# A change to a kernel

A Trainium2 kernel in Tile. Each change is traced through the code before it is run; then its result is given, and at the end why.

## The inputs

From the reference program:

~~~python
D_MODEL = 1024
BATCH = 1
SEQ = 512
DEPTH = 1
DEC_BATCH = 8
DEC_SEQ = 4
PAST_LEN = 4096
PAGE_SIZE = 128
D_RNN = D_MODEL
N_LRU_BLOCKS = 8
LRU_BLOCK = D_RNN // N_LRU_BLOCKS
CONV_LRU = 4
LRU_C = 8.0
N_HEADS = 8
N_KV = 2
HEAD_DIM = D_MODEL // N_HEADS
WINDOW = 128
N_BUCKETS = 32
MAX_EXACT = N_BUCKETS // 2
MAX_DISTANCE = 128
D_FF = 4 * D_MODEL
CONV_FF = 3
EPS = 1e-6
Q_COLS = N_HEADS * HEAD_DIM
KV_COLS = N_KV * HEAD_DIM
IN_COLS = D_RNN + Q_COLS + 2 * KV_COLS + 2 * D_MODEL
kernel_name = "hawk_swa_sink_convffn_step"
_drawn_inputs = setup_inputs
def setup_inputs(seed: int = 0) -> dict:
    key = jax.random.key(seed)
    ks = jax.random.split(key, 32)
    nrm = lambda k, shape, s: s * jax.random.normal(k, shape, jnp.float32)
    u = jax.random.uniform(ks[20], (DEPTH, D_RNN), jnp.float32, 0.9, 0.999)
    sa = u ** (1.0 / LRU_C)
    return {
        "x_prompt": nrm(ks[0], (BATCH, SEQ, D_MODEL), 1.0),
        "x_sample": nrm(ks[1], (DEC_BATCH, DEC_SEQ, D_MODEL), 1.0),
        "state_lru_h": nrm(ks[2], (DEPTH, DEC_BATCH, D_RNN), 0.5),
        "state_lru_conv": nrm(ks[3], (DEPTH, DEC_BATCH, CONV_LRU - 1, D_RNN), 1.0),
        "cache_win_k": nrm(ks[4], (DEPTH, DEC_BATCH, WINDOW, N_KV, HEAD_DIM), 1.0),
        "cache_win_v": nrm(ks[5], (DEPTH, DEC_BATCH, WINDOW, N_KV, HEAD_DIM), 1.0),
        "state_ffn_conv": nrm(ks[6], (DEPTH, DEC_BATCH, CONV_FF - 1, 2 * D_FF), 1.0),
        "norm_mix_pre": 1.0 + nrm(ks[7], (DEPTH, D_MODEL), 0.05),
        "norm_mix_post": 1.0 + nrm(ks[8], (DEPTH, D_MODEL), 0.05),
        "norm_ffn_pre": 1.0 + nrm(ks[9], (DEPTH, D_MODEL), 0.05),
        "norm_ffn_post": 1.0 + nrm(ks[10], (DEPTH, D_MODEL), 0.05),
        "w_in": nrm(ks[11], (DEPTH, D_MODEL, IN_COLS), D_MODEL ** -0.5),
        "conv_lru_w": nrm(ks[12], (DEPTH, CONV_LRU, D_RNN), CONV_LRU ** -0.5),
        "conv_lru_b": nrm(ks[13], (DEPTH, D_RNN), 0.01),
        "lru_wr": nrm(ks[14], (DEPTH, N_LRU_BLOCKS, LRU_BLOCK, LRU_BLOCK), LRU_BLOCK ** -0.5),
        "lru_br": nrm(ks[15], (DEPTH, D_RNN), 0.1),
        "lru_wi": nrm(ks[16], (DEPTH, N_LRU_BLOCKS, LRU_BLOCK, LRU_BLOCK), LRU_BLOCK ** -0.5),
        "lru_bi": nrm(ks[17], (DEPTH, D_RNN), 0.1),
        "lru_lambda": jnp.log(sa) - jnp.log1p(-sa),
        "w_lru_o": nrm(ks[18], (DEPTH, D_RNN, D_MODEL), D_RNN ** -0.5),
        "w_attn_o": nrm(ks[19], (DEPTH, Q_COLS, D_MODEL), Q_COLS ** -0.5),
        "w_out": nrm(ks[21], (DEPTH, D_MODEL, D_MODEL), D_MODEL ** -0.5),
        "attn_sink": nrm(ks[22], (DEPTH, N_HEADS), 1.0),
        "rel_bias": nrm(ks[23], (N_BUCKETS, N_HEADS), 0.5),
        "w_up": nrm(ks[24], (DEPTH, D_MODEL, 2 * D_FF), D_MODEL ** -0.5),
        "ffn_conv_w": nrm(ks[25], (DEPTH, CONV_FF, 2 * D_FF), CONV_FF ** -0.5),
        "ffn_conv_b": nrm(ks[26], (DEPTH, 2 * D_FF), 0.01),
        "w_down": nrm(ks[27], (DEPTH, D_FF, D_MODEL), D_FF ** -0.5),
    }
def setup_inputs(seed=0):
    import zlib
    import numpy as np
    out = dict(_drawn_inputs(seed))
    spreads = {}
    factors = {'ffn_conv_b': 6.958}
    for name, (base, spread) in spreads.items():
        noise = np.random.default_rng([zlib.crc32(name.encode()), seed]).standard_normal(out[name].shape)
        drawn = base * np.exp(spread * noise) if base else spread * noise
        out[name] = __import__('jax').numpy.asarray(drawn.astype(out[name].dtype))
    for name, factor in factors.items():
        out[name] = (out[name] * factor).astype(out[name].dtype)
    return out
~~~

## The kernel

This version passes the check below. Parts that the changes do not touch are left out, as marked.

~~~python
import math
from contextlib import ExitStack
import numpy as np
import concourse.bass as bass
import concourse.tile as tile
from concourse import mybir
from concourse.masks import make_identity
from concourse._compat import with_exitstack
F32 = mybir.dt.float32
F32R = mybir.dt.float32r
AF = mybir.ActivationFunctionType
ALU = mybir.AluOpType
AX = mybir.AxisListType
P = 128
D = 1024
KD = D // P
SEQ = 512
DB = 8
DT = 4
NS = DB * DT
NT = SEQ + NS
HALF = ((0, 256), (256, NT))
HALF2 = ((0, 272), (272, NT))
HN = 272
BP = SEQ - HN
NH = 8
NKV = 2
HD = 128
WIN = 128
NBK = 32
# ... lines 31 to 33 left out
NEG = -1.0e30
EPS = 1e-6
SCALE = HD ** -0.5
SKEY = 2 * WIN + NKV * NS
# ... lines 38 to 59 left out
FB = (1.0,)
LASTS = 4
HELD = 5
TY = 1
TX = 4
DNS = 5
LAST_PLACES = {29: ('p3', 'p1', 'a22'), 30: ('p3', 'p1', 'a22'), 31: ('p1', 'a22')}
FIRST = 5
# ... lines 68 to 74 stand in the diff
def _bucket(d):
    n = np.maximum(d, 0)
    nf = np.maximum(n, 1).astype(np.float32)
    large = 16 + (np.log(nf / np.float32(16)) / np.float32(math.log(8.0)) * np.float32(16)).astype(np.int32)
    return np.where(n < 16, n, np.minimum(large, NBK - 1))
def _shape_constants():
    t = np.arange(WIN)
    ohp = np.zeros((NBK, WIN), np.float32)
    ohp[_bucket(WIN - 1 - t), t] = 1.0
    ohs = np.zeros((DT, NBK, SKEY), np.float32)
    msk = np.full((2, DB // 2, NH, DT, SKEY), NEG, np.float32)
    for tq in range(DT):
        for kv in range(NKV):
            hs = slice(4 * kv, 4 * kv + 4)
            for j in range(WIN):
                dd = tq + WIN - j
                if 0 <= dd < WIN:
                    ohs[tq, _bucket(np.array(dd)), kv * WIN + j] = 1.0
                    msk[:, :, hs, tq, kv * WIN + j] = 0.0
            for b in range(DB):
                for tk in range(DT):
                    dd = tq - tk
                    if 0 <= dd < WIN:
                        col = 2 * WIN + kv * NS + b * DT + tk
                        ohs[tq, _bucket(np.array(dd)), col] = 1.0
                        msk[b // 4, b % 4, hs, tq, col] = 0.0
    hsel = np.zeros((NH, DB // 2, NH, DT), np.float32)
    for h in range(NH):
        hsel[h, :, h, :] = 1.0
    return {
        "c_ohp": ohp,
        "c_ohs": ohs.reshape(DT * NBK, SKEY),
        "c_msk": msk.reshape(2, P, SKEY),
        "c_hsel": hsel.reshape(NH, P),
    }
@with_exitstack
def hawk_step(ctx, tc, I, O):
    nc = tc.nc
    act, dve, pool, pe = nc.scalar, nc.vector, nc.gpsimd, nc.tensor
    keep = ctx.enter_context(tc.tile_pool(name="const", bufs=1))
    sp = ctx.enter_context(tc.tile_pool(name="slots", bufs=S_BUFS))
    wp = ctx.enter_context(tc.tile_pool(name="wsplit", bufs=W_BUFS))
    tp = ctx.enter_context(tc.tile_pool(name="temps", bufs=T_BUFS))
    rp = ctx.enter_context(tc.tile_pool(name="raw", bufs=RAW_BUFS))
    smp = ctx.enter_context(tc.tile_pool(name="small", bufs=4))
    psm = ctx.enter_context(tc.tile_pool(name="psm", bufs=3, space=bass.MemoryType.PSUM))
    psx = ctx.enter_context(tc.tile_pool(name="psx", bufs=5, space=bass.MemoryType.PSUM))
# ... lines 122 to 124 left out
    cp = mixer.enter_context(tc.tile_pool(name="mixer_const", bufs=1))
    mixer.enter_context(tc.manual_schedule(engines={act.engine, dve.engine, pool.engine}))
    def S(name, dt=F32):
        return sp.tile([P, SLOT], dt, tag="s", name=name)
    def T(name, dt=F32):
        return tp.tile([P, FLAT + 4], dt, tag="t", name=name)
    def RAW(name):
        return rp.tile([P, D], F32, tag="raw", name=name)
    def PM(name):
        return psm.tile([P, 512], F32, tag="mm", name=name)
    def PX(name):
        return psx.tile([P, 512], F32, tag="aux", name=name)
    def SM(name, shape, tag="sm"):
        return smp.tile(shape, F32, tag=tag, name=name)
    def f32(ap):
        return ap.bitcast(F32)
    def mm(out, l, r, start, stop):
        pe.matmul(out, l, r, start=start, stop=stop)
    def sub(out, a, b):
        dve.tensor_tensor(out=out, in0=a, in1=b, op=ALU.subtract)
    def mul(out, a, b):
        dve.tensor_tensor(out=out, in0=a, in1=b, op=ALU.mult)
    def add(out, a, b):
# ... lines 148 to 154 stand in the diff
    def sides():
        for e in sorted((e for e in side if e[0] <= now[0]), key=lambda e: e[:2]):
            try:
                e[0] = now[0] + (next(e[2]) or 1)
            except StopIteration:
                side.remove(e)
    def tick(target=0, dt=1):
        now[0] += dt
# ... lines 163 to 171 stand in the diff
            f()
        last.clear()
# ... lines 174 to 183 stand in the diff
    def wsrc(key):
        kind = key[0]
        if kind in ("wr", "wi"):
            return I["lru_" + kind][0, 4 * key[1]:4 * key[1] + 4].rearrange("n c d -> c n d")
        w = {"in": w_in, "lo": I["w_lru_o"][0], "ao": I["w_attn_o"][0], "out": I["w_out"][0]}[kind]
        c = key[-1]
        return w[:, c * P:(c + 1) * P].rearrange("(k p) n -> p k n", p=P)
    qkv_order = (16, 18, 8, 9, 10, 11, 17, 19, 12, 13, 14, 15)
    order = [("in", c) for c in qkv_order]
    order += [("in", c) for c in range(8)]
    order += [("in", 28 + c) for c in range(5)] + [("wg", 0)] + [("in", 28 + c) for c in range(5, 8)]
    order += [("ao", c) for c in range(8)] + [("wg", 1)]
    order += [("in", 20 + c) for c in range(8)]
    order += [("lo", c) for c in range(8)]
    order += [("out", c) for c in range(8)]
    wpos = {k: i for i, k in enumerate(order)}
    in_slots = {("out", c) for c in range(3, 8)} | {("in", c) for c in qkv_order[3:FIRST]}
    wraw, wunits, wnext = {}, {}, [0]
    def wname(i):
        return "_".join(str(z) for z in order[i])
    def wload(i):
        key = order[i]
        raw = wraw[i] = rp.tile([P, KD, P], F32, tag="raw", name="raw_" + wname(i))
        if key[0] == "wg":
            for z, nme in enumerate(("lru_wr", "lru_wi")):
                nc.sync.dma_start(out=raw[:, 4 * z:4 * z + 4, :],
                                  in_=I[nme][0, 4 * key[1]:4 * key[1] + 4].rearrange("n c d -> c n d"))
        else:
            nc.sync.dma_start(out=raw, in_=wsrc(key))
    def wclaim(target):
        target = min(target, 2 * len(order))
        for i in range(len(wraw), min(len(order), (target + 1) // 2 + 2)):
            if target:
                wload(i)
# ... lines 218 to 224 stand in the diff
            if order[i] in in_slots:
                t_ = S(f"w{x}{u}_{wname(i)}", F32R)[:, 0:512]
                t_ = t_.rearrange("p (k n) -> p k n", k=4)
            else:
# ... lines 229 to 235 stand in the diff
        (eng or dve).tensor_tensor(out=hl[1], in0=raw, in1=f32(hl[0]), op=ALU.subtract)
    def upto(key, a, look):
        return 2 * (wpos[key] + look) + a + 1
    class Full:
        def __init__(self, name, half=HALF):
            self.name, self.half, self.t = name, half, {}
        def alloc(self, k):
            new = S if k or self.name not in APART else (lambda nm, dt: cp.tile([P, SLOT], dt, name=nm))
            self.t[k] = (new(f"{self.name}H{k}", F32R), new(f"{self.name}L{k}", F32R))
            return self.t[k]
        def get(self, k, a, j):
            lo, hi = self.half[a]
            return self.t[k][j][:, lo:hi]
    class Pairs:
        half = HALF2
        def __init__(self, name):
            self.name, self.t = name, {}
        def get(self, k, a, j):
# ... lines 254 to 259 stand in the diff
            wh, wl = (wunits[2 * wpos[key] + k // 4][j][:, k % 4, :] for j in range(2))
            xh, xl = X.get(k, a, 0), X.get(k, a, 1)
            mm(ps[:, :n], wh, xh, k == 0, False)
            mm(ps[:, :n], wh, xl, False, False)
            mm(ps[:, :n], wl, xh, False, k == KD - 1)
    def step(key, X, a, done, target=None, look=2, quick=False):
        first_ = key == order[0] and a == 0
        ps = first_ps if first_ else PM("pm" + "_".join(str(z) for z in key) + f"_{a}")
        if first_:
            pass
        elif quick:
            mmhalf(ps, key, X, a, range(4))
            now[0] += 0.5
# ... lines 273 to 282 stand in the diff
    TOK = [(i * P, P, xp[i * P:(i + 1) * P, :]) for i in range(4)] + [(SEQ, NS, xs)]
    rows_a = cp.tile([32, P], F32, name="rows_a")
    act.dma_start(out=rows_a[0:8, :], in_=I["norm_mix_pre"].rearrange("o (k p) -> (o k) p", p=P))
    warm = keep.tile([P, 1], F32, name="warm")
    act.activation(warm, epst, AF.Sqrt)
    xt = {}
    def xload(i, halves=(0, 1)):
        t0, n, src = TOK[i]
        for z in halves:
            xt[i, z] = S(f"x{i}_{z}")
            nc.sync.dma_start(out=xt[i, z][:n, 0:512], in_=src[:, 512 * z:512 * z + 512])
    raw0 = wraw[0] = rp.tile([P, KD, P], F32, tag="raw", name="raw_" + wname(0))
    for z in range(2):
        xload(0, (z,))
# ... lines 297 to 310 stand in the diff
        nc.sync.dma_start(out=rows_a[r:r + 8, :], in_=I[nme].rearrange("o (k p) -> (o k) p", p=P))
    pv = keep.tile([P, 96], F32, name="pv")
# ... lines 313 to 319 stand in the diff
    for z in range(KEEP):
        dummy(z)
    G_PRE, G_POST, G_FPRE, G_FPOST, C_W, C_B, C_BR, C_BI, C_LAM = 0, 8, 16, 24, 32, 64, 72, 80, 88
    def newton_rstd(r, v, s_, sq):
        act.activation(s_, sq, AF.Sqrt, scale=1.0 / D, bias=epst)
        dve.tensor_scalar(v, sq, 1.0 / D, EPS, ALU.mult, ALU.add)
        dve.reciprocal(r, s_)
        mul(s_, r, r)
        stt(s_, s_, -0.5, v, ALU.mult, ALU.mult)
        stt(r, s_, 1.5, r, ALU.add, ALU.mult)
    h = Full("h")
    for k in range(KD):
        h.alloc(k)
    ss = cp.tile([P, 4, 5], F32, name="ss")
    dve.memset(ss, 1.0)
    def xsquare(i, z, on_act):
        n = TOK[i][1]
        j_, x_, o_ = T(f"jk{i}_{z}")[:n, 0:512], xt[i, z][:n, 0:512], ss[:n, z, i:i + 1]
        if on_act:
            act.activation(j_, x_, AF.Square, accum_out=o_)
        else:
            dve.scalar_tensor_tensor(out=j_, in0=x_, scalar=1.0, in1=x_, op0=ALU.mult, op1=ALU.mult, accum_out=o_)
    def xsquares(i):
        xsquare(i, 0, True)
        xsquare(i, 1, False)
# ... lines 345 to 351 left out
    def hsplit(k, a, ps):
        g = pv[:, G_PRE + k:G_PRE + k + 1]
        act.activation(h.get(k, a, 0), ps, AF.Copy, scale=g)
        stt(h.get(k, a, 1), ps, g, f32(h.get(k, a, 0)), ALU.mult, ALU.subtract)
    xsquare(0, 0, True)
    xsquare(1, 0, False)
    act.copy(pv[:, 0:8], ps0[:, 0:8])
    u0, u1 = wclaim(2)
    first_ps = PM("pm_first")
    def first_mm(k, i0, i1, start=False, stop=False):
        mm(first_ps[:, :256], wunits[k // 4][i0][:, k % 4, :], h.get(k, 0, i1), start, stop)
    ps_ta = []
    def turn_a(z):
        for kk in (2 * z, 2 * z + 1):
# ... lines 366 to 388 stand in the diff
    def keep_a(k):
        act.copy(xn[k][:, 0:256], ps_ta[k // 2][:, k % 2 * 256:k % 2 * 256 + 256])
    def keep_b(k, ps):
        (dve.tensor_copy if k % 4 > 1 else act.copy)(xn[k][:, 256:NT], ps[:, :288])
    def put_away():
# ... lines 394 to 400 stand in the diff
            ps = PX(f"ps_tb{k}")
            for i in (2, 3, 4):
                t0, n, _ = TOK[i]
                pe.transpose(ps[:, t0 - 256:t0 - 256 + n], xtile(i, k), ident[:n, :n])
# ... lines 405 to 410 stand in the diff
        spans = [(TOK[i][0] - t0, TOK[i][1], i) for i in range(i0, i1)]
        n = spans[-1][0] + spans[-1][1]
        last.append(lambda: xrstd(i0, i1))
        for o, w, i in spans:
# ... lines 415 to 425 stand in the diff
        last.extend(lambda k=k: keep_a(k) for k in range(6))
        yield
        turn_b(range(4))
        last.extend(lambda k=k: keep_a(k) for k in (6, 7))
        yield
        turn_b(range(4, KD))
        last.extend(lambda i=i: xsquares(i) for i in (3, 4))
        yield
        yield from roots(2, 5)
        dve.tensor_scalar(rq, ss[:, 1, 0:4], SCALE, None, ALU.mult)
    rows_b = cp.tile([64, P], F32, name="rows_b")
    nc.sync.dma_start(out=rows_b[0:32, :], in_=I["conv_lru_w"].rearrange("o t (k p) -> (o t k) p", p=P))
    for r, nme in ((32, "conv_lru_b"), (40, "lru_br"), (48, "lru_bi"), (56, "lru_lambda")):
        nc.sync.dma_start(out=rows_b[r:r + 8, :], in_=I[nme].rearrange("o (k p) -> (o k) p", p=P))
    fv = keep.tile([P, 256], F32, name="fv")
    rows_f = cp.tile([P, 2, P], F32, name="rows_f")
    fw = I["ffn_conv_w"].rearrange("o t (k p) -> (o t k) p", p=P)
    nc.sync.dma_start(out=rows_f[:, 0, :], in_=fw[0:128, :])
    nc.sync.dma_start(out=rows_f[0:64, 1, :], in_=fw[128:192, :])
    nc.sync.dma_start(out=rows_f[64:128, 1, :], in_=I["ffn_conv_b"].rearrange("o (k p) -> (o k) p", p=P))
    cc = cp.tile([P, 8], F32, name="cc")
    cneg = cp.tile([P, 8], F32, name="cneg")
    la = cp.tile([P, 8], F32, name="la")
    lz = cp.tile([P, 8], F32, name="lz")
    lz2 = cp.tile([P, 8], F32, name="lz2")
    st_rows = [S(f"st_rows{z}") for z in range(2)]
    for z, t_ in enumerate(st_rows):
        zs = slice(512 * z, 512 * z + 512)
        nc.sync.dma_start(out=t_[0:24, 0:512], in_=I["state_lru_conv"][0, :, :, zs].rearrange("b i d -> (b i) d"))
        nc.sync.dma_start(out=t_[24:32, 0:512], in_=I["state_lru_h"][0, :, zs])
    stT = cp.tile([P, KD, 32], F32, name="stT")
    def params():
        ps = PX("ps_rows")
        pe.transpose(ps[:, 0:32], rows_a[:, :], ident[:32, :32])
        pe.transpose(ps[:, 32:96], rows_b[:, :], ident[:64, :64])
        pe.transpose(ps[:, 128:256], rows_f[:, 0, :], ident)
        pe.transpose(ps[:, 256:384], rows_f[:, 1, :], ident)
        px = PX("ps_st")
        for k in range(KD):
            pe.transpose(px[:, k * 32:(k + 1) * 32], st_rows[k // 4][:32, (k % 4) * P:(k % 4 + 1) * P], ident[:32, :32])
# ... lines 466 to 468 left out
        dve.tensor_copy(stT, px[:, 0:256].rearrange("p (k r) -> p k r", k=KD))
# ... lines 470 to 472 left out
        act.activation(la, la, AF.Exp, scale=-1.0)
# ... lines 474 to 476 left out
        pmul = lambda o, x, y: pool.tensor_tensor(out=o, in0=x, in1=y, op=ALU.mult)
        pmul(lz, lz, la)
        pmul(lz2, lz, lz)
        pool.tensor_scalar(cc, lz2, 1.0 / 17.0, 1.0 / 15.0, ALU.mult, ALU.add)
# ... lines 481 to 484 left out
        pool.tensor_scalar(la, lam, -1.0, 0.0, ALU.mult, ALU.max)
        pool.tensor_scalar(cc, cc, 2.0, None, ALU.mult)
        pool.tensor_tensor(out=cc, in0=cc, in1=la, op=ALU.add)
        pool.tensor_scalar(cneg, cc, -8.0, None, ALU.mult)
        pool.tensor_scalar(cc, cc, 8.0, None, ALU.mult)
        yield
    sinkb = cp.tile([P, NH], F32, name="sinkb")
    nc.sync.dma_start(out=sinkb, in_=I["attn_sink"].partition_broadcast(P))
    sink8 = cp.tile([NH, 1], F32, name="sink8")
    nc.sync.dma_start(out=sink8, in_=I["attn_sink"].rearrange("o h -> h o"))
    hsel = cp.tile([NH, P], F32, name="hsel")
    nc.sync.dma_start(out=hsel, in_=I["c_hsel"])
    sinkr = cp.tile([P, 1], F32, name="sinkr")
    lt = cp.tile([P, DB // 2, NH, DT], F32, name="lt")
    pool.memset(lt, 0.0)
    rel4 = cp.tile([P, NH], F32, name="rel4")
    for t in range(DT):
        nc.sync.dma_start(out=rel4[32 * t:32 * t + 32, :], in_=I["rel_bias"])
    biasS = cp.tile([P, 2, SKEY], F32, name="biasS")
# ... lines 504 to 517 stand in the diff
            for b in range(DB // 2):
                pool.tensor_copy(lt[32 * t:32 * t + 32, b, :, t], rel4[32 * t:32 * t + 32, :])
        ohs = T("ohs")[:, 0:SKEY]
        nc.sync.dma_start(out=ohs, in_=I["c_ohs"])
        mk = []
        for g in range(2):
            m_ = T(f"mk{g}")[:, 0:SKEY]
            nc.sync.dma_start(out=m_, in_=I["c_msk"][g])
            mk.append(m_)
        yield 2
        ps = PX("ps_bs")
        mm(ps[:, 0:SKEY], lt.rearrange("p b h t -> p (b h t)"), ohs, True, True)
        mm(ps[:, 384:385], hsel, sink8, True, True)
# ... lines 531 to 535 left out
    def load_rep(hp):
        r = rscr[2 * hp:2 * hp + 2, :]
        pool.dma_start(out=rrep[hp], in_=bass.AP(r.tensor, r.offset, [[3 * WIN, 2], [0, P], [1, 3 * WIN]]))
    def load_btab(hp):
        bt = S(f"btab{hp}")[:, 0:512].rearrange("p (h j) -> p h j", h=2)
        src = rrep[hp][:, :, :]
        a = bass.AP(src.tensor, src.offset + WIN - 1, [[3 * WIN - 1, P], [3 * WIN * P, 2], [1, 2 * WIN]])
        pool.dma_start(out=bt, in_=a)
        btab[hp] = bt
    def cache_shift():
        for src, dst in (("cache_win_k", "s_win_k"), ("cache_win_v", "s_win_v")):
            act.dma_start(out=O[dst][0, :, 0:WIN - DT, :, :].rearrange("b j k d -> b (j k d)"),
                           in_=I[src][0, :, DT:WIN, :, :].rearrange("b j k d -> b (j k d)"))
        yield
    qs = cp.tile([P, DB, NH, DT], F32, name="qs")
    kn = cp.tile([P, NKV, NS], F32, name="kn")
    vn = cp.tile([P, NKV, NS], F32, name="vn")
    Q, K, V, A = Full("q"), Full("k"), Full("v"), Full("a")
    def split_ps(X, k, a, ps, extra=()):
        n = HALF[a][1] - HALF[a][0]
        act.activation(X.get(k, a, 0), ps[:, :n], AF.Copy)
        for dst, src in extra:
            act.copy(dst, src)
        sub(X.get(k, a, 1), ps[:, :n], f32(X.get(k, a, 0)))
    def scaled(dst, ps, a):
        lo, hi = HALF[a]
        mul(dst, ps[:, :hi - lo], rep[:, lo:hi])
# ... lines 563 to 568 left out
    def k_out(kv, kt):
        px = PX(f"pk{kv}")
        pe.transpose(px[:, 0:P], kt, ident)
# ... lines 572 to 576 left out
    def k_done(kv, a, ps):
        t = T(f"ks{kv}_{a}")
        scaled(t[:, 0:HALF[a][1] - HALF[a][0]], ps, a)
        if a == 0:
            K.alloc(kv)
            last.append(lambda: split_ps(K, kv, a, t))
        else:
            kt = SM(f"klast{kv}", [P, P])
            last.append(lambda: split_ps(K, kv, a, t, [(kn[:, kv, :], t[:, 256:288]), (kt, t[:, 128:256])]))
            start_at(now[0] + 2, k_out(kv, kt))
    vtmp = {}
    def v_tok(kv, v):
        px = PX(f"pv{kv}")
        for n in range(4):
            pe.transpose(px[:, n * P:(n + 1) * P], v[:, n * P:(n + 1) * P], ident)
        yield
        vh, vl = V.alloc(kv)
        act.activation(vh[:, 0:512], px, AF.Copy)
# ... lines 595 to 599 left out
    def v_done(kv, a, ps):
        lo, hi = HALF[a]
        if a == 0:
            vtmp[kv] = T(f"v{kv}")
        v = vtmp[kv]
        scaled(v[:, lo:hi], ps, a)
        if a == 1:
            act.copy(vn[:, kv, :], v[:, SEQ:NT])
            start_at(now[0] + 1, v_tok(kv, v))
    def softmax_a(s3, nh, sink, nm):
        st = SM("st_" + nm, [P, 6, 2], "st")
        mx, ng, sm, dn, ex = (st[:, z, :nh] for z in range(5))
        dve.tensor_reduce(mx, s3, AX.X, ALU.max)
        dve.tensor_tensor(out=mx, in0=mx, in1=sink, op=ALU.max)
        dve.tensor_scalar(ng, mx, -1.0, None, ALU.mult)
        sub(dn, sink, mx)
        for j in range(nh):
            act.activation(s3[:, j, :], s3[:, j, :], AF.Exp, bias=ng[:, j:j + 1], accum_out=sm[:, j:j + 1])
        act.activation(ex, dn, AF.Exp)
        return sm, ex
    def softmax_b(s3, nh, sm, ex):
# ... lines 621 to 627 stand in the diff
            mul(qs[:, :, hd, :], qs[:, :, hd, :], r)
        yield
    pvps = {}
    def attn_unit(hp, n):
        kv, np_ = hp // 2, n // 2
        nk = 1 if n == 0 else 2
        w = nk * P
        k0 = (n + 1) * P - w
        kh, kl = (K.t[kv][j][:, k0:k0 + w] for j in range(2))
        ps = PX(f"psc{hp}_{n}")
        for j in range(2):
            qh, ql = (Q.t[2 * hp + j][z][:, n * P:(n + 1) * P] for z in range(2))
            o = ps[:, j * w:(j + 1) * w]
            mm(o, qh, kh, True, False)
            mm(o, ql, kh, False, False)
            mm(o, qh, kl, False, True)
        yield
        s = T(f"s{hp}_{n}")
        s3 = s[:, 0:2 * w].rearrange("p (h j) -> p h j", h=2)
        stt(s3, ps[:, 0:2 * w].rearrange("p (h j) -> p h j", h=2), rq[:, n:n + 1], btab[hp][:, :, 2 * WIN - w:2 * WIN],
            ALU.mult, ALU.add)
        se = softmax_a(s3, 2, sinkb[:, 2 * hp:2 * hp + 2], f"{hp}_{n}")
        yield
        softmax_b(s3, 2, *se)
        yield
        pt = PX(f"pt{hp}_{n}")
        for ch in range(nk):
            for j in range(2):
                pe.transpose(pt[:, (2 * ch + j) * P:(2 * ch + j + 1) * P], s3[:, j, ch * P:(ch + 1) * P], ident)
        yield
        tH, tL = T(f"tH{hp}_{n}", F32R), T(f"tL{hp}_{n}", F32R)
        act.activation(tH[:, 0:2 * w], pt[:, 0:2 * w], AF.Copy)
        sub(tL[:, 0:2 * w], pt[:, 0:2 * w], f32(tH[:, 0:2 * w]))
        yield
        if n % 2 == 0:
            pvps[hp] = PX(f"pvp{hp}_{np_}")
        pvp = pvps[hp]
        o = pvp[:, (n % 2) * 256:(n % 2 + 1) * 256]
        for ch in range(nk):
            vh, vl = (V.t[kv][z][:, k0 + ch * P:k0 + (ch + 1) * P] for z in range(2))
            th, tl = (x[:, ch * 256:(ch + 1) * 256] for x in (tH, tL))
            mm(o, vh, th, ch == 0, False)
            mm(o, vl, th, False, False)
            mm(o, vh, tl, False, ch == nk - 1)
        if n % 2 == 1:
            yield
            for j in range(2):
                hd = 2 * hp + j
# ... lines 676 to 678 left out
                oh, ol = (A.get(hd, 0, z) if np_ == 0 else A.t[hd][z][:, 256:512] for z in range(2))
                oh, ol = (x.rearrange("p (n q) -> p n q", n=2) for x in (oh, ol))
                act.activation(oh, src, AF.Copy)
                sub(ol, src, f32(oh))
    vnt = cp.tile([NKV * NS, HD], F32, name="vnt")
    pso = [None]
    def sample_rows():
        px = PX("pkn")
        pe.transpose(px[:64, 0:P], kn.rearrange("p k n -> p (k n)"), ident)
        pe.transpose(px[:64, P:2 * P], vn.rearrange("p k n -> p (k n)"), ident)
# ... lines 689 to 692 left out
        for t_, dst in ((knt, "s_win_k"), (vnt, "s_win_v")):
# ... lines 694 to 696 left out
    def sample_attn(g):
# ... lines 698 to 705 left out
        for half in range(2):
# ... lines 707 to 713 left out
        for half in range(2):
            kt = S(f"kcT{g}{half}")
            act.activation(kt[:, 0:512], pxs[half], AF.Copy)
            kcT.append(kt)
        yield
        ps = PX(f"pss{g}")
        qg = qs[:, 4 * g:4 * g + 4, :, :].rearrange("p b h t -> p (b h t)")
        mm(ps[:, 2 * WIN:SKEY], qg, kn.rearrange("p k n -> p (k n)"), True, True)
        for b in range(4):
            mm(ps[32 * b:32 * b + 32, 0:2 * WIN], qs[:, 4 * g + b, :, :].rearrange("p h t -> p (h t)"),
               kcT[b // 2][:, (b % 2) * 256:(b % 2) * 256 + 256], True, True)
        yield
        s = T(f"ss{g}")
        stt(s[:, 0:SKEY], ps[:, 0:SKEY], SCALE, biasS[:, g, :], ALU.mult, ALU.add)
        s3 = s[:, 0:SKEY].rearrange("p (o j) -> p o j", o=1)
        se = softmax_a(s3, 1, sinkr, f"smp{g}")
        yield
        softmax_b(s3, 1, *se)
        yield
        px = PX(f"pst{g}")
        pe.transpose(px[:, 0:P], s[:, 0:P], ident)
        pe.transpose(px[:, P:2 * P], s[:, P:2 * P], ident)
        pe.transpose(px[:64, 2 * P:3 * P], s[:, 2 * P:SKEY], ident)
        yield
        pt = T(f"spt{g}")
        dve.tensor_copy(pt[:, 0:2 * P], px[:, 0:2 * P])
        dve.tensor_copy(pt[:64, 2 * P:3 * P], px[:64, 2 * P:3 * P])
        po = PX(f"pso{g}")
        mm(po[:, 0:HD], pt[:64, 2 * P:3 * P], vnt, True, False)
        for kv in range(NKV):
            for b in range(4):
                mm(po[32 * b:32 * b + 32, 0:HD], pt[:, kv * P + 32 * b:kv * P + 32 * b + 32],
                   vraw[:, b, kv * HD:(kv + 1) * HD], False, kv == NKV - 1)
        yield
        so = T(f"so{g}")[:, 0:HD]
        dve.tensor_copy(so, po[:, 0:HD])
        yield
        px = PX(f"psot{g}")
        pe.transpose(px[:, 0:P], so, ident)
        yield
        ov = px[:, 0:P].rearrange("p (b h t) -> p b h t", b=4, h=NH)
        for hd in range(NH):
            oh, ol = (A.t[hd][z][:, SEQ + 16 * g:SEQ + 16 * g + 16].rearrange("p (b t) -> p b t", b=4)
                      for z in range(2))
            act.activation(oh, ov[:, :, hd, :], AF.Copy)
            sub(ol, ov[:, :, hd, :], f32(oh))
    stage = cp.tile([P, KD, 36], F32, name="stage")
    L = Full("l", HALF2)
    xrt, xc, rg, lt_t = {}, {}, {}, {}
    def xr_done(c, a, ps):
        if a == 0:
            xr = xrt[c] = T(f"xr{c}")
            pool.memset(xr[:, 0:3], 0.0)
            pool.tensor_copy(xr[:, SEQ + 3:SEQ + 3 + 7 * DB].rearrange("p (b i) -> p b i", b=DB)[:, :, 0:3],
                             stT[:, c, 0:24].rearrange("p (b i) -> p b i", b=DB))
            scaled(xr[:, 3:259], ps, 0)
            return
        xr = xrt[c]
        smpv = xr[:, SEQ + 3:SEQ + 3 + 7 * DB].rearrange("p (b i) -> p b i", b=DB)
        mul(xr[:, 259:515], ps[:, 0:256], rep[:, 256:512])
        mul(smpv[:, :, 3:7], ps[:, 256:288].rearrange("p (b t) -> p b t", b=DB),
            rep[:, SEQ:NT].rearrange("p (b t) -> p b t", b=DB))
# ... lines 776 to 782 stand in the diff
        for t in range(1, 4):
            wv = pv[:, C_W + 8 * t + c:C_W + 8 * t + c + 1]
            stt(xc[c][:, 0:FLAT], xr[:, t:t + FLAT], wv, xc[c][:, 0:FLAT], ALU.mult, ALU.add)
        pool.tensor_copy(stage[:, c, 0:3], xr[:, SEQ:SEQ + 3])
        pool.tensor_copy(stage[:, c, 3:27].rearrange("p (b i) -> p b i", b=DB), smpv[:, :, 4:7])
    def gates(c):
        xH, xL = T(f"xcH{c}", F32R), T(f"xcL{c}", F32R)
        act.activation(xH[:, 0:FLAT], xc[c][:, 0:FLAT], AF.Copy)
        sub(xL[:, 0:FLAT], xc[c][:, 0:FLAT], f32(xH[:, 0:FLAT]))
        rg[c] = cp.tile([P, SLOT], F32, name=f"rg{c}") if c < RG_APART else S(f"rg{c}")
        yield
        pss = []
        for z in range(2):
            wh, wl = (wunits[2 * wpos["wg", c // 4] + z][j][:, c % 4, :] for j in range(2))
            for a in range(2):
                f0 = slice(a * (FLAT // 2), (a + 1) * (FLAT // 2))
                ps = PX(f"pg{z}{a}_{c}")
                o = ps[:, :FLAT // 2]
                mm(o, wh, xH[:, f0], True, False)
                mm(o, wh, xL[:, f0], False, False)
                mm(o, wl, xH[:, f0], False, True)
                pss.append(ps)
        yield
        ig = T(f"ig{c}")
        for z, bcol, dst in ((0, C_BR, rg[c]), (1, C_BI, ig)):
# ... lines 808 to 813 stand in the diff
        t1 = lt_t[c] = T(f"lt{c}")[:, 0:FLAT]
        act.activation(r_t := T(f"th{c}")[:, 0:FLAT], r, AF.Tanh, scale=cc[:, c:c + 1])
        act.activation(r, r, AF.Exp, scale=cneg[:, c:c + 1])
        a2 = t1
        pool.tensor_tensor(out=a2, in0=r, in1=r, op=ALU.mult)
        yield
        stt(t1, a2, 1.0, r_t, ALU.add, ALU.mult)
        dve.tensor_scalar(t1, t1, 0.0, None, ALU.max)
        pool.memset(t1[:, 0:1], 1.0)
    def lru_scan(c):
        r, t1, ix = rg[c], lt_t[c], xc[c]
        act.activation(t1, t1, AF.Sqrt)
        pool.tensor_tensor(out=ix[:, 0:FLAT], in0=ix[:, 0:FLAT], in1=t1, op=ALU.mult)
# ... lines 827 to 830 left out
        hs = T(f"hs{c}")
        dve.tensor_tensor_scan(hs[:, 0:FLAT], r[:, 0:FLAT], ix[:, 0:FLAT], 0.0, ALU.mult, ALU.add)
# ... lines 833 to 835 left out
        oh, ol = (x[:, SEQ:NT].rearrange("p (b t) -> p b t", b=DB) for x in (lh, ll))
        act.activation(lh[:, 0:SEQ], hs[:, 0:SEQ], AF.Copy)
        act.activation(oh, hv[:, :, 0:4], AF.Copy)
# ... lines 839 to 842 left out
    def lru_states():
        o_t = rp.tile([36, D], F32, tag="raw", name="lru_rows")
        for hf in range(2):
            px = PX(f"plr{hf}")
            for j in range(4):
                pe.transpose(px[:36, j * P:(j + 1) * P], stage[:, 4 * hf + j, :], ident)
            yield
            dve.tensor_copy(o_t[:, hf * 512:(hf + 1) * 512], px[:36, :])
        pool.dma_start(out=O["p_lru_conv"][0, 0], in_=o_t[0:3, :])
        pool.dma_start(out=O["s_lru_conv"][0].rearrange("b i d -> (b i) d"), in_=o_t[3:27, :])
        pool.dma_start(out=O["p_lru_h"][0], in_=o_t[27:28, :])
        pool.dma_start(out=O["s_lru_h"][0], in_=o_t[28:36, :])
        yield
    def once(f, *args):
        f(*args)
# ... lines 858 to 869 stand in the diff
    start_at(19, sample_rows())
    start_at(SAMPLE[0] - 4, scale_qs())
    for g in range(2):
        start_at(SAMPLE[g] - 3, sample_attn(g))
    for c in range(8):
        start_at(GATES[c], gates(c))
        start_at(EXPS[c], lru_exp(c))
        start_at(SCANS[c], lru_scan(c))
    handlers = {16: (k_done, 0), 17: (k_done, 1), 18: (v_done, 0), 19: (v_done, 1)}
    for hd in range(NH):
# ... lines 880 to 883 left out
    for z, c in enumerate(qkv_order[:FIRST]):
        step(("in", c), h, 0, in_done(c), target=2 * z + 4 if z + 2 <= FIRST else 2 * FIRST)
    for z, c in enumerate(qkv_order[:FIRST]):
        step(("in", c), h, 1, in_done(c), target=2 * FIRST + (0, 2, 4, 6, 6)[z])
    for c in qkv_order[FIRST:]:
# ... lines 889 to 891 left out
        for a in range(2):
            step(("in", c), h, a, lambda a, ps, c=c: xr_done(c, a, ps))
    sg, gl = {}, {}
    def gate_done(dst, c, name, raw):
        def f(a, ps):
            lo, hi = HALF[a]
            if a == 0:
# ... lines 899 to 905 stand in the diff
    for c in range(8):
        raw = 42 + 2 * c < GATES[0] + 1
        for a in range(2):
            step(("in", 28 + c), h, a, gate_done(sg, c, "ga", raw), look=1 if now[0] + 1 >= GATES[0] else 2)
        if raw:
            start_at(GATES[0] + c + 1, once(gate_later, sg, c))
    def ao_done(c):
        def f(a, ps):
            lo, hi = HALF[a]
            mul(sg[c][:, lo:hi], sg[c][:, lo:hi], ps[:, :hi - lo])
        return f
    for c in range(8):
        for a in range(2):
            step(("ao", c), A, a, ao_done(c), look=1 if now[0] + 1 <= GATES[3] + 2 else 2)
    for c in range(8):
        raw = 75 + 2 * c > GATES[7] + 1 and c < 7
        for a in range(2):
            step(("in", 20 + c), h, a, gate_done(gl, c, "gl", raw), look=1 if now[0] + 1 <= GATES[7] + 2 else 2)
        if raw:
            start_at(SCANS[7] + c - 1, once(gate_later, gl, c))
    start_at(now[0] + 8, lru_states())
    x1 = [S(f"x1_{k}") for k in range(KD)]
    def x_again():
        for k in range(KD):
            nc.sync.dma_start(out=x1[k][:, 0:NT], in_=xdram[k])
        yield
    start_at(now[0] + 3, x_again())
    M = Pairs("m")
    def lo_done(c):
        def f(a, ps):
            lo, hi = HALF2[a]
            g = gl[c][:, lo:hi]
            mul(g, g, ps[:, :hi - lo])
            pool.tensor_tensor(out=g, in0=g, in1=sg[c][:, lo:hi], op=ALU.add)
            def split_m():
                act.activation(M.get(c, a, 0), g, AF.Copy)
                sub(M.get(c, a, 1), g, f32(M.get(c, a, 0)))
            late.append(split_m)
# ... lines 944 to 948 left out
    def stats(acc, nch, nm, more=None):
        ps = PX("pst_" + nm)
        for z in range(nch):
            mm(ps[:, z:z + 1], acc[:, z * P:(z + 1) * P], ones[:, 0:1], z == 0, more is None and z == nch - 1)
        for z in range(nch if more is not None else 0):
            mm(ps[:, z:z + 1], more[:, z * P:(z + 1) * P], ones[:, 0:1], False, z == nch - 1)
# ... lines 955 to 958 left out
    def diag(r, n, nm):
        dg = T("dg_" + nm)
        for z in range((n + P - 1) // P):
            w = min(P, n - z * P)
            dve.tensor_scalar(dg[:, z * P:z * P + w], ident[:, :w], r[:, z:z + 1], None, ALU.mult)
        return dg
    def spread(dg, n, nm):
        rep = PX("rep_" + nm)
        mm(rep[:, :n], ones, dg[:, :n], True, True)
# ... lines 968 to 1004 left out
    def norm_chain(a, acc):
# ... lines 1006 to 1008 left out
        with tc.high_priority(offset=HP):
            r = stats(acc, nch, f"m{a}")
            yield YS[a]
            dg = diag(r, n, f"m{a}")
        yield YA[a]
        with tc.high_priority(offset=HP):
            rep = spread(dg, n, f"m{a}")
# ... lines 1016 to 1043 left out
        with tc.high_priority(offset=HP):
            r = stats(acc2, nch, f"f{a}")
            yield YS[a]
            dg = diag(r, n, f"f{a}")
        yield YB[a]
        with tc.high_priority(offset=HP):
            rep = spread(dg, n, f"f{a}")
# ... lines 1051 to 1108 left out
        def f(a, ps):
            lo, hi = HALF2[a]
            n = hi - lo
            act.activation(mt[c][:, lo:hi], ps[:, :n], AF.Copy)
            sq_sum(acc, mt[c][:, lo:hi], n, c == 0, f"wo{a}_{c}")
        return f
    QL = 32 // CH - 1
# ... lines 1116 to 1135 left out
    held = [x for x in halves_ if x[1] == QL - 1 and x[2] >= HELD and x[3] == 0]
# ... lines 1137 to 1144 left out
        if key[0] in "eq":
# ... lines 1146 to 1156 left out
        if key in raws:
# ... lines 1158 to 1172 left out
            raws[key] = raw = rp.tile([P, KD, P], F32, tag="raw", name=nm)
# ... lines 1174 to 1180 left out
        if key[0] in "eq":
# ... lines 1182 to 1202 left out
    def do_high(key):
        src, hl = source(key), []
# ... lines 1205 to 1213 left out
    def do_low(key):
        hl, src = usplit[key]
# ... lines 1216 to 1232 left out
    at, more = [0], [0]
# ... lines 1234 to 1257 left out
    def product(ps, ws, nm, start, stop):
        for k in range(4):
            wh, wl = (ws[j][:, k, :] for j in range(2))
# ... lines 1261 to 1306 left out
    turn, todo = [0], {}
# ... lines 1308 to 1311 left out
    def slot(k=1, lag=1, limit=10 ** 6):
# ... lines 1313 to 1351 left out
        ps, e = pst.setdefault(p_, {}), e_.setdefault(p_, {})
# ... lines 1353 to 1394 left out
    def down(q, c, a, done):
        lo, hi = HALF[a]
        ps = PM(f"pmdn_{q}_{c}_{a}")
        for k in range(CH):
            wh, wl = (usplit["dl", k, c // 4][j][:, c % 4, :] if q == QL else usplit["dn", q, c][j][:, k, :]
# ... lines 1400 to 1406 left out
        def f(a, ps):
            lo, hi = HALF[a]
            if q == 0:
                if a == 0:
                    ft[c] = S(f"ft{c}")
                act.activation(ft[c][:, lo:hi], ps[:, :hi - lo], AF.Copy)
            else:
                add(ft[c][:, lo:hi], ft[c][:, lo:hi], ps[:, :hi - lo])
# ... lines 1415 to 1455 left out
    at[0], s_ = nearly - AHEAD, 0
# ... lines 1457 to 1478 left out
    def finish_b(acc):
        lo, hi = HALF[1]
        n = hi - lo
        dg = diag(stats(acc, 3, "o1", sq7), n, "o1")
        yield FB[0]
        rep = spread(dg, n, "o1")
# ... lines 1485 to 1490 left out
    def rows_t(i):
        t0, nn, _ = TOK[i]
        dst = yp[t0:t0 + nn, :] if i < 4 else ys
# ... lines 1494 to 1503 left out
        def f(a, ps):
            lo, hi = HALF[a]
            n = hi - lo
            f_ = ft[c][:, lo:hi]
            add(f_, f_, ps[:, :n])
            if c < 7:
                sq_sum(acc, f_, n, c == 0, f"ft{a}_{c}")
            else:
                sq_sum(sq7, f_, n, True, "")
# ... lines 1513 to 1522 left out
    def tokens(i, kk):
        ps = PM(f"ptok{i}_{kk}")
        t = slice(i * P, (i + 1) * P)
        for k in range(CH):
            wh, wl = (usplit["dl", k, kk][j].rearrange("p k n -> p (k n)") for j in range(2))
# ... lines 1528 to 1549 left out
    def ends(z):
        ps = PM(f"pend{z}")
        o = ps[:, 0:256]
        for k in range(CH):
            wh, wl = (usplit["dl", k, 1][j].rearrange("p k n -> p (k n)")[:, 256 * z:256 * z + 256]
# ... lines 1555 to 1587 left out
        ps = tokens(i, kk)
# ... lines 1589 to 1632 left out
def kernel(**inputs):
# ... lines 1634 to 1636 left out
    arrays, I, O = {}, {}, {}
    for name in _INS:
        a = np.ascontiguousarray(inputs[name])
        arrays[f"in_{name}_dram"] = a
        I[name] = nc.dram_tensor(f"in_{name}_dram", a.shape, mybir.dt.from_np(a.dtype), kind="ExternalInput").ap()
    for name, a in _shape_constants().items():
        arrays[f"in_{name}_dram"] = a
        I[name] = nc.dram_tensor(f"in_{name}_dram", a.shape, mybir.dt.from_np(a.dtype), kind="ExternalInput").ap()
    for i, (name, shape) in enumerate(_OUTS):
        O[name] = nc.dram_tensor(f"out_{i}_dram", shape, F32, kind="ExternalOutput").ap()
# ... lines 1647 to 1650 left out
~~~

## The check

Each version is built for the chip and then run in the instruction-level simulator with its race detector on. The run must end, and the outputs must be finite and agree with the reference within bounds. A version can fail by a data race, a semaphore race, a deadlock, NaN or inf, wrong values, a read of memory that it has not written, or a refusal by the build. The simulator fills memory that was never written with NaN and refuses most reads of bytes that still belong to an earlier tile. Tile gives a tile its slot at its first write; tiles of one tag take their slots in the order in which the code first writes them, while other ready work may be reordered; a deadlock over slots is found when the kernel is built.

## Change 1, to the kernel above

~~~diff
--- before.py
+++ after.py
@@ -68,7 +68,9 @@
 ATTN = (8, 10, 12, 14, 16, 18, 20, 22, 24, 27, 30, 33, 36, 39, 42, 45)
 SAMPLE = (41, 46)
 WARM = 5
-KEEP = 2
+KEEP = 3
+FILL = 2
+TURNED = 8
 GATES = (51, 53, 55, 57, 73, 74, 75, 76)
 EXPS = (58, 59, 60, 61, 78, 79, 80, 81)
 SCANS = (62, 63, 65, 67, 82, 83, 85, 86)
@@ -148,7 +150,7 @@
         dve.tensor_tensor(out=out, in0=a, in1=b, op=ALU.add)
     def stt(out, a, s_, b, op0, op1):
         dve.scalar_tensor_tensor(out=out, in0=a, scalar=s_, in1=b, op0=op0, op1=op1)
-    side, now, serial, late, last = [], [0], [0], [], []
+    side, now, serial, late, last, mids, after = [], [0], [0], [], [], [], []
     def start_at(t, gen):
         serial[0] += 1
         side.append([t, serial[0], gen])
@@ -163,9 +165,12 @@
         todo = late[:]
         late.clear()
         split = [wsplit_hi(u) for u in wclaim(target)]
-        sides()
-        for f in todo:
+        parts_ = [sides, lambda: [f() for f in todo]]
+        for f in parts_ if now[0] < TURNED else parts_[::-1]:
             f()
+        for f in after:
+            f()
+        after.clear()
         for u in split:
             wsplit_lo(*u)
         for f in last:
@@ -174,10 +179,10 @@
     def flush():
         while side or late:
             tick()
+    ones = keep.tile([P, P], F32, name="ones")
+    pool.memset(ones, 1.0)
     ident = keep.tile([P, P], F32, name="ident")
     make_identity(nc, ident)
-    ones = keep.tile([P, P], F32, name="ones")
-    pool.memset(ones, 1.0)
     epst = keep.tile([P, 1], F32, name="epst")
     pool.memset(epst, EPS)
     w_in, w_up, w_dn = I["w_in"][0], I["w_up"][0], I["w_down"][0]
@@ -218,7 +223,7 @@
         got = list(range(wnext[0], target))
         wnext[0] = max(wnext[0], target)
         return got
-    def wsplit_hi(un):
+    def wsplit_hi(un, eng=None):
         i, u = un // 2, un % 2
         hl = []
         for x in "hl":
@@ -229,7 +234,10 @@
                 t_ = wp.tile([P, 4, P], F32R, tag="w", name=f"w{x}{u}_{wname(i)}")
             hl.append(t_)
         raw = wraw[i][:, 4 * u:4 * u + 4, :]
-        act.activation(hl[0], raw, AF.Copy)
+        if eng is None:
+            act.activation(hl[0], raw, AF.Copy)
+        else:
+            eng.tensor_copy(hl[0], raw)
         wunits[un] = hl
         return raw, hl
     def wsplit_lo(raw, hl, eng=None):
@@ -254,6 +262,17 @@
             if (k // 2, a) not in self.t:
                 self.t[k // 2, a] = [S(f"{self.name}{x}{k // 2}_{a}", F32R) for x in "HL"]
             return self.t[k // 2, a][j][:, (k % 2) * HN:(k % 2 + 1) * HN]
+    def mmhalf_low_last(ps, key, X, a):
+        wh, wl = ([wunits[2 * wpos[key] + k // 4][j][:, k % 4, :] for k in range(KD)] for j in range(2))
+        n = X.half[a][1] - X.half[a][0]
+        for k in range(KD):
+            mm(ps[:, :n], wh[k], X.get(k, a, 0), k == 0, False)
+            mm(ps[:, :n], wh[k], X.get(k, a, 1), False, False)
+        for f in mids:
+            f()
+        mids.clear()
+        for k in range(KD):
+            mm(ps[:, :n], wl[k], X.get(k, a, 0), False, k == KD - 1)
     def mmhalf(ps, key, X, a, ks=range(KD)):
         n = X.half[a][1] - X.half[a][0]
         for k in ks:
@@ -273,10 +292,14 @@
             sides()
             mmhalf(ps, key, X, a, range(4, 8))
             done(a, ps)
+        elif len(wunits) <= 2 * FIRST and a == 0 and key in order[1:3]:
+            mmhalf_low_last(ps, key, X, a)
         else:
             mmhalf(ps, key, X, a)
         tick(upto(key, a, look) if target is None else target, 0.5 if quick else 1)
-        if not quick:
+        if first_:
+            after.append(lambda: mids.insert(1, lambda: done(a, ps)))
+        elif not quick:
             (last if len(wunits) <= 2 * FIRST and a == 0 else late).append(lambda: done(a, ps))
     xp = I["x_prompt"][0]
     xs = I["x_sample"].rearrange("b t d -> (b t) d")
@@ -297,14 +320,14 @@
         xload(1, (z,))
         nc.sync.dma_start(out=raw0[:, 4 * z:4 * z + 4, :], in_=wsrc(order[0])[:, 4 * z:4 * z + 4, :])
     wload(1)
+    relx = cp.tile([NBK, NH], F32, name="relx")
+    nc.sync.dma_start(out=relx, in_=I["rel_bias"])
+    ohp = T("ohp")[:NBK, 0:WIN]
+    nc.sync.dma_start(out=ohp, in_=I["c_ohp"])
     xload(2)
     wload(2)
     xload(3)
     xload(4)
-    relx = cp.tile([NBK, NH], F32, name="relx")
-    nc.sync.dma_start(out=relx, in_=I["rel_bias"])
-    ohp = T("ohp")[:NBK, 0:WIN]
-    nc.sync.dma_start(out=ohp, in_=I["c_ohp"])
     wload(3)
     wload(4)
     for r, nme in ((8, "norm_mix_post"), (16, "norm_ffn_pre"), (24, "norm_ffn_post")):
@@ -313,7 +336,7 @@
     pw = PM("ps_warm")
     ps0 = PX("ps_rows_a0")
     def dummy(z):
-        mm(pw[:, (z % 4) * P:(z % 4 + 1) * P], ones, ident, True, True)
+        mm(pw[:, (z % 4) * P:(z % 4 + 1) * P], ones, ones, True, True)
     for z in range(WARM):
         dummy(z)
     pe.transpose(ps0[:, 0:8], rows_a[0:8, :], ident[0:8, 0:8])
@@ -366,23 +389,29 @@
             ps_ta.append(PX(f"ps_ta{kk}"))
             for q in range(4):
                 pe.transpose(ps_ta[-1][:, q * P:(q + 1) * P], xtile(q % 2, 2 * kk + q // 2), ident)
+    def first_low(z):
+        for k in range(4 * z, 4 * z + 4):
+            first_mm(k, 1, 0, stop=k == KD - 1)
     turn_a(0)
+    for z in range(FILL):
+        dummy(z)
     ks = (0, 2, 1, 3, 4, 6, 5, 7)
     for q, k in enumerate(ks):
-        if q == 4:
-            xsquare(1, 1, False)
-            wsplit_lo(*wsplit_hi(u1), eng=pool)
+        if q in (0, 4):
+            raw, hl = wsplit_hi((u0, u1)[q // 4], eng=dve)
         hsplit(k, 0, ps_ta[k // 2][:, k % 2 * 256:k % 2 * 256 + 256])
-        if q == 0:
-            wsplit_lo(*wsplit_hi(u0), eng=pool)
+        if q in (0, 4):
+            wsplit_lo(raw, hl, eng=pool)
         first_mm(k, 0, 0, start=q == 0)
-        if q:
+        if q not in (0, 4):
             first_mm(ks[q - 1], 0, 1)
-        if q == 2:
+        if q == 3:
+            first_mm(k, 0, 1)
+            first_low(0)
             turn_a(1)
     first_mm(ks[-1], 0, 1)
-    for k in range(KD):
-        first_mm(k, 1, 0, stop=k == KD - 1)
+    first_low(1)
+    xsquare(1, 1, False)
     xn = [S(f"xn{k}") for k in range(KD)]
     xdram = drp.tile([KD, P, NT], F32, name="xdram")
     tb = []
@@ -394,7 +423,7 @@
         for k in range(KD):
             pool.dma_start(out=xdram[k], in_=xn[k][:, 0:NT])
             yield
-    rep = S("rep")
+    rep = cp.tile([P, NT], F32, name="rep")
     rq = cp.tile([P, 4], F32, name="rq")
     def turn_b(ks):
         for k in ks:
@@ -405,6 +434,7 @@
             tb.append(ps)
             last.append(lambda k=k, ps=ps: hsplit(k, 1, ps[:, :288]))
         last.extend(lambda k=k, ps=tb[k]: keep_b(k, ps) for k in ks)
+    ps_ohp = []
     def roots(i0, i1):
         dg = T(f"dg_{i0}")
         t0 = TOK[i0][0]
@@ -415,11 +445,19 @@
             last.append(lambda o=o, w=w, i=i: dve.tensor_scalar(dg[:, o:o + w], ident[:, :w], ss[:, 1, i:i + 1], None,
                                                                 ALU.mult))
         yield
-        ps = PX(f"ps_rep{i0}")
-        mm(ps[:, 0:n], ones, dg[:, 0:n], True, True)
-        act.copy(rep[:, t0:t0 + n], ps[:, 0:n])
+        def spread_roots():
+            ps = PX(f"ps_rep{i0}")
+            mm(ps[:, 0:n], ones, dg[:, 0:n], True, True)
+            if not i0:
+                mm(ps[:NH, 256:256 + WIN], relx, ohp, True, True)
+                ps_ohp.append(ps)
+            act.copy(rep[:, t0:t0 + n], ps[:, 0:n])
+        if i0:
+            spread_roots()
+        else:
+            mids.insert(0, spread_roots)
     def norms():
-        last.append(lambda: xsquare(0, 1, True))
+        xsquare(0, 1, True)
         yield from roots(0, 2)
         last.append(lambda: xsquares(2))
         yield
@@ -504,14 +542,12 @@
     rscr = drp.tile([NH, 3 * WIN], F32, name="rscr")
     rrep = [drp.tile([2, P, 3 * WIN], F32, name=f"rrep{hp}") for hp in range(4)]
     btab = {}
+    rvec = T("rvec")[:NH, 0:3 * WIN]
     def attn_tables():
-        ps = PX("ps_ohp")
-        mm(ps[:NH, 0:WIN], relx, ohp, True, True)
-        rvec = T("rvec")[:NH, 0:3 * WIN]
         pool.memset(rvec, NEG)
         yield
-        dve.tensor_copy(rvec[:, WIN:2 * WIN], ps[:NH, 0:WIN])
-        pool.dma_start(out=rscr, in_=rvec)
+        mids.append(lambda: dve.tensor_copy(rvec[:, WIN:2 * WIN], ps_ohp[0][:NH, 256:256 + WIN]))
+        mids.append(lambda: pool.dma_start(out=rscr, in_=rvec))
         yield
     def sample_tables():
         for t in range(DT):
@@ -621,7 +657,7 @@
         add(sm, sm, ex)
         dve.reciprocal(sm, sm)
         for j in range(nh):
-            dve.tensor_scalar(s3[:, j, :], s3[:, j, :], sm[:, j:j + 1], None, ALU.mult)
+            after.append(lambda j=j: act.activation(s3[:, j, :], s3[:, j, :], AF.Copy, scale=sm[:, j:j + 1]))
     def scale_qs():
         r = rep[:, SEQ:NT].rearrange("p (b t) -> p b t", b=DB)
         for hd in range(NH):
@@ -776,7 +812,7 @@
         xc[c] = S(f"xc{c}")
         act.activation(xc[c][:, 0:FLAT], xr[:, 0:FLAT], AF.Identity, bias=pv[:, C_B + c:C_B + c + 1],
                        scale=pv[:, C_W + c:C_W + c + 1])
-        late.append(lambda: xr_taps(c))
+        after.append(lambda: xr_taps(c))
     def xr_taps(c):
         xr = xrt[c]
         smpv = xr[:, SEQ + 3:SEQ + 3 + 7 * DB].rearrange("p (b i) -> p b i", b=DB)
@@ -808,6 +844,7 @@
             for a in range(2):
                 f0 = slice(a * (FLAT // 2), (a + 1) * (FLAT // 2))
                 act.activation(dst[:, f0], pss[2 * z + a][:, :FLAT // 2], AF.Sigmoid, bias=pv[:, bcol + c:bcol + c + 1])
+        yield
         mul(xc[c][:, 0:FLAT], ig[:, 0:FLAT], xc[c][:, 0:FLAT])
     def lru_exp(c):
         r = rg[c][:, 0:FLAT]
@@ -858,12 +895,12 @@
         yield
     start_at(1, norms())
     start_at(13, put_away())
-    start_at(3, attn_tables())
+    start_at(1, attn_tables())
     start_at(9, params())
     start_at(14, cache_shift())
     for hp in range(4):
-        start_at((4, 6, 13, 20)[hp], once(load_rep, hp))
-        start_at((5, 10, 17, 26)[hp], once(load_btab, hp))
+        start_at((3, 5, 11, 18)[hp], once(load_rep, hp))
+        start_at((4, 8, 15, 24)[hp], once(load_btab, hp))
     start_at(12, sample_tables())
     for u, (hp, n) in enumerate((hp, n) for hp in range(4) for n in range(4)):
         start_at(ATTN[u], attn_unit(hp, n))
@@ -899,7 +936,7 @@
                 dst[c] = S(f"{name}{c}")
             scaled(dst[c][:, lo:hi], ps, a)
             if a == 1 and not raw:
-                gate_later(dst, c)
+                start_at(now[0] + 1, once(gate_later, dst, c))
         return f
     def gate_later(dst, c):
         act.activation(dst[c][:, 0:NT], dst[c][:, 0:NT], AF.Sigmoid)
~~~

### Trace

1. Hunks in order.
- Constants: `KEEP` 3, `FILL` 2, `TURNED` 8.
- New lists `mids`, `after`. `tick` runs `sides` before `todo` below tick 8 and the reverse from then on, then drains `after`.
- `ones` set before `ident`.
- `wsplit_hi` gains `eng`.
- `mmhalf_low_last` for two steps; the first `done` goes through `after` into `mids`.
- DMA order of `relx`, `ohp` (T tag).
- Dummies multiply `ones` by `ones`.
- First product reordered, `xsquare(1, 1)` later.
- `rep` moves from the S tag to `cp`.
- `spread_roots` delayed, with the `ohp` product in columns 256:384 of its bank.
- `rvec` and table timings earlier.
- Softmax scaling to ScalarE through `after`.
- `xr_taps` through `after`; extra `yield` in `gates`; `gate_later` one tick later.

2. First product by hand. q=0: split of `u0`, then high(0) with start. q=1: high(2), xlow(0). q=2: high(1), xlow(2). q=3: high(3), xlow(1), then `first_mm(k, 0, 1)` gives xlow(3), `first_low(0)` gives weight-low 0..3, and `turn_a(1)` fills `ps_ta[2]`, `ps_ta[3]`. q=4: split of `u1`, high(4), xlow skipped. q=5: high(6), xlow(4). q=6: high(5), xlow(6). q=7: high(7), xlow(5). Then xlow(7) and weight-low 4..7 with stop at 7. That is 24 products, each once, one start first and one stop last. Is anything read early? `wunits[0]` exists from q=0, `wunits[1]` from q=4, and `hsplit(4)` follows `turn_a(1)`. Closed.

3. `eng.tensor_copy(hl[0], raw)` on VectorE: SBUF to SBUF, same shape [P,4,P], F32 to F32R. VectorE already writes F32R tiles in `sub`. Pool then subtracts from raw, with both operands in SBUF. If rounding happens at the write, the split is as before. The Trainium skill does not say how VectorE rounds F32R; a small residue of doubt remains.

4. Timeline of `mids`. Step 1 calls `tick` before it appends to `after`. Tick 1: `norms` writes `xsquare(0, 1)` and queues `xrstd` and the diagonal in `last`; `attn_tables` memsets `rvec`. `last` runs, so `dg` is complete. Only then does step 1 append its insertion to `after`. Step 2 (key 18) finds `mids` empty. Tick 2: `norms` resumes first (lower serial), giving mids=[spread]; `attn_tables` appends copy and DMA; `after` inserts `done` at 1. The list is [spread, done0, copy, dma]. Step 3 (key 8, in `order[1:3]`) drains it. `spread` writes `rep[:, 0:256]` and fills `ps_ohp`; `k_done` then reads that `rep`; the copy reads `ps_ohp[0]`; the DMA writes `rscr`. Every producer precedes its reader. `load_rep(0)` at tick 3 comes after step 3, and `load_btab(0)` at 4 after that.

5. Does the shared bank corrupt anything? Spread covers columns 0:256 and finishes as its own group; the `ohp` product starts in 256:384. By the Trainium skill's PSUM page, a start clears bits, not data, and the first group adds nothing later. The readers are ScalarE (0:256) and VectorE (256:384) in one bank; same-bank accesses by two engines within a tensor are serialized by Tile. 384 columns fit in 512.

6. PM slots, three: `pw`, `first_ps`, step 2. Step 3 reuses `pw`, whose last dummies are earlier. Step 4 needs `first_ps` freed: `done0` ran inside step 3. Step 5 needs step 2's, whose `done` runs in tick 3's `last`. No cycle.

7. PX slots, five: `ps0` and four `ps_ta`. `ps_rep0` takes the slot of `ps0`, read by `act.copy(pv...)` long before. Tick 3 `keep_a` 0..5 frees three; with `ps_rep0` freed, `turn_b(range(4))` at tick 4 gets exactly four, `ps_ta[3]` still held until that tick's `last`. The second `turn_b`, at tick 5, follows `keep_b` 0..3. It fits exactly.

8. Second half of `rep`. Norms ticks: 3 keeps, 4 and 5 turn, 6 roots(2,5), 7 `spread_roots` immediate. Step 6's `k_done(0, 1)` sits in `late` and runs at tick 7. Is it before `rep[:, 256:544]` exists? 7 < 8, so `sides` goes first. At tick 8, where the order flips, `rep` is already complete. This closes the most suspicious place.

9. `after` for softmax. `softmax_b` appends; the unit yields 1. The transposes come at least one tick later, and `tick` drains `after` first. With quick steps, `sides` at x.5 gives a due time x+1.5, while `after` drains at x+1. The lambda binds `j`; `s3`, `sm` are per call. `scale=` with a [P,1] column is a legal ScalarE operand, already used by `hsplit`. The `st` tiles live a little longer than before, but units start two or more ticks apart and four slots exist.

10. `gates`: start g, products g+1, sigmoid g+2, `mul` g+3. For c=0, 54 against EXPS 58 and SCANS 62; c=3, 60 against 61; c=7, 79 against 81. `xc` is multiplied before the scan. `ig` holds a T slot longer: at tick 60 lt0, lt1, lt2, th2, ig3 live, five; `T_BUFS` is left out. Attention overlapped with the other mixer work already uses several T tiles, so five looks modest.

11. `gate_later` one tick later. sg7's done is near tick 59 and its sigmoid near 60, while `ao_done(7)` is near 74. gl7: done near 91, sigmoid 92, `lo_done(7)` near 106. gl6, raw: done near 89, sigmoid at 91. All consumers are later. `xr_taps` runs in the tick of its `xc` write, long before `gates(0)` at 51.

12. S slots. `rep` no longer holds one. The early `btab` windows, 4 to 5, 8 to 10, 15 to 17 and 24 to 26, are disjoint and each takes one slot: the net is not above the old. The flip puts allocations in `todo` ahead of releases in `sides` of the same tick; outside those windows the freed slot of `rep` gives one spare. `S_BUFS` is left out, so some deadlock risk stays. `cp` grows by 544*4 = 2176 B per partition; the total cannot be formed.

13. `relx` and `ohp` are loaded before their product in step 3. `rvec` is memset at tick 1 over all columns, then its middle is overwritten. `xsquare(1, 1)` is before `xrstd(0, 2)`. `ones` is memset before the dummies. No unwritten read.

14. Weighing: no certain fault follows. The riskiest new access is `k_done` reading `rep` from `mids`, closed by `mids.insert(0, spread_roots)` ahead of `mids.insert(1, ...)`, and for the second half by `if now[0] < TURNED`. What remains possible is a slot deadlock from the flipped order, then space in `cp`. A pass is forecast.

Verdict before the run: it passes the check (chance of passing: 80 in 100).

### Result

The version passed the check.

## Why change 1 passed

A near version deadlocked:

~~~text
DeadlockException: Deadlock detected!
Tile ps_rep0_384 (needed by I-385, InstMatmult from kernel.py::143) is waiting for a slot of tag 'aux' of pool 'psx' (bufs=5); all of that tag's slots are held by ps_ohp_359, ps_ta0_175, ps_ta1_180, ps_ta2_211, ps_ta3_216.
Tile raw_in_12_670 (needed by I-671, InstDMACopy from kernel.py::216) is waiting for a slot of tag 'raw' of pool 'raw' (bufs=5); all of that tag's slots are held by raw_in_10_134, raw_in_11_401, raw_in_17_447, raw_in_19_624, raw_in_9_132.
If the tiles on a line above must be live at the same time, raise bufs= for their tag or give some of them another tag.
  line 1681, in kernel: with tile.TileContext(nc) as tc:
~~~

From that version to this one:

~~~diff
--- before.py
+++ after.py
@@ -71,4 +71,5 @@
 KEEP = 3
 FILL = 2
+TURNED = 8
 GATES = (51, 53, 55, 57, 73, 74, 75, 76)
 EXPS = (58, 59, 60, 61, 78, 79, 80, 81)
@@ -165,7 +166,7 @@
         late.clear()
         split = [wsplit_hi(u) for u in wclaim(target)]
-        for f in todo:
+        parts_ = [sides, lambda: [f() for f in todo]]
+        for f in parts_ if now[0] < TURNED else parts_[::-1]:
             f()
-        sides()
         for f in after:
             f()
@@ -434,4 +435,5 @@
             last.append(lambda k=k, ps=ps: hsplit(k, 1, ps[:, :288]))
         last.extend(lambda k=k, ps=tb[k]: keep_b(k, ps) for k in ks)
+    ps_ohp = []
     def roots(i0, i1):
         dg = T(f"dg_{i0}")
@@ -447,4 +449,7 @@
             ps = PX(f"ps_rep{i0}")
             mm(ps[:, 0:n], ones, dg[:, 0:n], True, True)
+            if not i0:
+                mm(ps[:NH, 256:256 + WIN], relx, ohp, True, True)
+                ps_ohp.append(ps)
             act.copy(rep[:, t0:t0 + n], ps[:, 0:n])
         if i0:
@@ -542,7 +547,5 @@
         pool.memset(rvec, NEG)
         yield
-        ps = PX("ps_ohp")
-        mm(ps[:NH, 0:WIN], relx, ohp, True, True)
-        mids.append(lambda: dve.tensor_copy(rvec[:, WIN:2 * WIN], ps[:NH, 0:WIN]))
+        mids.append(lambda: dve.tensor_copy(rvec[:, WIN:2 * WIN], ps_ohp[0][:NH, 256:256 + WIN]))
         mids.append(lambda: pool.dma_start(out=rscr, in_=rvec))
         yield
~~~

The tight place is the five 'aux' slots while step 3 runs `mids`. `ps_ta[0]` to `ps_ta[3]` are still live, because `keep_a` is queued only from tick 3. One slot, formerly that of `ps0`, is left.

The near version spent it on `PX("ps_ohp")`. The message shows `ps_rep0` waiting while `ps_ohp` and the four `ps_ta` tiles hold all five. `ps_ohp` is released by the `rvec` copy, which `mids` puts behind `spread_roots` and the first `done`. That `done` is a VectorE multiply reading `rep`, which needs `ps_rep0`. VectorE and ScalarE keep the written order under `manual_schedule`, so neither that copy nor `keep_a` can overtake: a cycle. The 'raw' line is likely a consequence.

Here `mm(ps[:NH, 256:256 + WIN], relx, ohp, True, True)` writes the same tile as the spread, in columns 256:384, and `ps_ohp.append(ps)` hands it on. Four tiles plus `ps_rep0` make five. The second start clears only bits, as the Trainium skill's PSUM page states, and the spread's 256 columns are already complete. The deciding rule, five slots for the tag 'aux' and a tile holding one until its last read, comes from the message and the code.

On a chip. No chip run of this version is shown, and a pass in the simulator leaves that open.

The trace in hindsight. The forecast was right, and step 7 decided it: `ps0`'s slot goes to `ps_rep0`, the four `ps_ta` tiles hold the rest, and `turn_b(range(4))` finds four at tick 4. Step 4 supplies the `mids` order [spread, done0, copy, dma], and step 5 the shared bank. The closing step names the `rep` order as the main risk and leaves out the bank sharing that the near version shows to be decisive. Step 3 left F32R rounding on VectorE open; steps 10 and 12 rested on `T_BUFS`, `S_BUFS` and a `cp` total that are not printed. The result settles these for the simulator. Step 8's order was also reversed in the near version, where `k_done(0, 1)` would precede its `rep` half; not run.

To carry over. When a PSUM tile's reader is deferred in a list behind another tile's allocation and use, count the tag's live slots at that moment and check that the release is not queued, on an in-order engine, behind work that needs the new slot.
